# A change to a kernel

A Trainium2 kernel in Tile. Each change is traced through the code before it is run; then its result is given, and at the end why.

## The inputs

From the reference program:

~~~python
D_MODEL = 1024
BATCH = 1
SEQ = 2048
DEPTH = 2
DEC_BATCH = 1
DEC_SEQ = 512
PAST_LEN = 128
GLA_HEADS = 4
GLA_DK = 128
GLA_DV = 128
GLA_KW = GLA_HEADS * GLA_DK
GLA_WIDTH = GLA_HEADS * GLA_DV
GLA_RANK = 16
GLA_TAU = 16.0
GLA_CHUNK = 64
SWA_HEADS = 8
SWA_KV_HEADS = 2
SWA_GROUP = SWA_HEADS // SWA_KV_HEADS
SWA_HD = 64
SWA_WIDTH = SWA_HEADS * SWA_HD
SWA_KVW = SWA_KV_HEADS * SWA_HD
WINDOW = 128
BLOCK = 128
REL_BUCKETS = 32
REL_MAX_DIST = 128
CONV_WIDTH = D_MODEL
CONV_K = 3
DN_ALPHA = (2 * DEPTH) ** 0.25
DN_BETA = (8 * DEPTH) ** -0.25
LN_EPS = 1e-5
NORM_EPS = 1e-6
N_EVEN = (DEPTH + 1) // 2
N_ODD = DEPTH // 2
EVEN_SPLITS = (GLA_KW, GLA_KW, GLA_WIDTH, GLA_WIDTH, 2 * GLA_RANK, SWA_WIDTH, SWA_KVW, SWA_KVW, SWA_WIDTH)
EVEN_IN = sum(EVEN_SPLITS)
EVEN_MIX = GLA_WIDTH + SWA_WIDTH
ODD_IN = 4 * CONV_WIDTH
kernel_name = "hybrid_gla_swa_shortconv_encoder"
_drawn_inputs = setup_inputs
def setup_inputs(seed: int = 0) -> dict:
    key = jax.random.key(seed)
    ks = jax.random.split(key, 20)
    nrm = lambda k, shape, s: jax.random.normal(k, shape, jnp.float32) * s
    return {
        "x_prompt": nrm(ks[0], (BATCH, SEQ, D_MODEL), 1.0),
        "x_sample": nrm(ks[1], (DEC_BATCH, DEC_SEQ, D_MODEL), 1.0),
        "w_in_even": nrm(ks[2], (N_EVEN, D_MODEL, EVEN_IN), D_MODEL ** -0.5),
        "gla_w_up_fwd": nrm(ks[3], (N_EVEN, GLA_RANK, GLA_KW), GLA_RANK ** -0.5),
        "gla_b_fwd": nrm(ks[4], (N_EVEN, GLA_KW), 0.01),
        "gla_w_up_bwd": nrm(ks[5], (N_EVEN, GLA_RANK, GLA_KW), GLA_RANK ** -0.5),
        "gla_b_bwd": nrm(ks[6], (N_EVEN, GLA_KW), 0.01),
        "gla_norm_g": 1.0 + nrm(ks[7], (N_EVEN, GLA_DV), 0.01),
        "swa_sink": nrm(ks[8], (N_EVEN, SWA_HEADS), 0.5),
        "rel_bias": nrm(ks[9], (REL_BUCKETS, SWA_HEADS), 0.5),
        "w_out_even": nrm(ks[10], (N_EVEN, EVEN_MIX, D_MODEL), EVEN_MIX ** -0.5 * DN_BETA),
        "w_in_odd": nrm(ks[11], (N_ODD, D_MODEL, ODD_IN), D_MODEL ** -0.5),
        "conv_w": nrm(ks[12], (N_ODD, CONV_K, CONV_WIDTH), CONV_K ** -0.5),
        "w_out_odd": nrm(ks[13], (N_ODD, CONV_WIDTH, D_MODEL), CONV_WIDTH ** -0.5 * DN_BETA),
        "ln_g": 1.0 + nrm(ks[14], (DEPTH, D_MODEL), 0.01),
        "ln_b": nrm(ks[15], (DEPTH, D_MODEL), 0.01),
    }
def setup_inputs(seed=0):
    import zlib
    import numpy as np
    out = dict(_drawn_inputs(seed))
    spreads = {}
    factors = {'gla_w_up_fwd': 4.976,
     'gla_b_fwd': 26.457,
     'gla_w_up_bwd': 4.897,
     'gla_b_bwd': 24.829,
     'gla_norm_g': 27.114,
     'swa_sink': 64.0,
     'rel_bias': 7.166,
     'ln_g': 3.842,
     'ln_b': 3.696}
    for name, (base, spread) in spreads.items():
        noise = np.random.default_rng([zlib.crc32(name.encode()), seed]).standard_normal(out[name].shape)
        drawn = base * np.exp(spread * noise) if base else spread * noise
        out[name] = jnp.asarray(drawn.astype(out[name].dtype))
    for name, factor in factors.items():
        out[name] = (out[name] * factor).astype(out[name].dtype)
    return out
~~~

## The kernel

This version passes the check below. Parts that the changes do not touch are left out, as marked.

~~~python
import math
import numpy as np
import concourse.bass as bass
import concourse.bacc as bacc
import concourse.tile as tile
from concourse import mybir
from concourse.bass_utils import run_bass_kernel_spmd
F32 = mybir.dt.float32
F32R = mybir.dt.float32r
I32 = mybir.dt.int32
AF = mybir.ActivationFunctionType
ALU = mybir.AluOpType
PSUM = bass.MemoryType.PSUM
D = 1024
# ... lines 15 to 24 left out
def make_layout(i):
# ... lines 26 to 33 left out
    ch = np.concatenate([ka, qa, kb, qb, za, zbp], 1)
# ... lines 35 to 55 left out
    a["sink"] = np.ascontiguousarray(np.broadcast_to(np.asarray(i["swa_sink"])[0], (128, 8)))
    a["relb"] = np.asarray(i["rel_bias"])
    a["ln_g"] = np.asarray(i["ln_g"])
    a["ln_b"] = np.asarray(i["ln_b"])
# ... lines 60 to 63 left out
    for n, s in enumerate(LEVELS):
# ... lines 65 to 68 left out
    large = 8 + (np.log(np.maximum(n, 1) / 8) / np.log(128 / 8) * 8).astype(np.int32)
    bucket = (r > 0) * 16 + np.where(n < 8, n, np.minimum(large, 15))
# ... lines 71 to 74 left out
    a["mline"] = np.ascontiguousarray(np.broadcast_to(np.where(ok, 0.0, NEG).astype(f), (8, 512)))
# ... lines 76 to 82 left out
def mk(t, off, dims):
    b = t[:]
    return bass.AP(b.tensor, b.offset + off, [list(b.ap[0])] + [list(d) for d in dims])
class Model:
    def __init__(self):
        self.clock = dict.fromkeys(("tensor", "vector", "scalar", "gpsimd", "sync"), 0.0)
        self.bus = 0.0
# ... lines 90 to 95 stand in the diff
            return None
        return min((n for n in ring if n not in self.held), key=self.idle)
# ... lines 98 to 103 stand in the diff
        ring = self.rings[tag]
        name = tile.tensor.name
        if old is not None:
            ring.remove(old)
            self.free[name] = self.idle(old)
        ring.append(name)
# ... lines 110 to 116 stand in the diff
            if ins[0].dtype == F32R:
# ... lines 118 to 127 stand in the diff
        for x in outs + ins:
            n = x.tensor.name
            w, by = self.written.get(n, (0.0, ""))
            if by != engine:
                at = max(at, w)
            at = max(at, self.free.get(n, 0.0))
# ... lines 134 to 145 stand in the diff
                self.last = max(self.last, end)
        for x in outs:
            if x.tensor.name not in self.dram:
                self.written[x.tensor.name] = (end, engine)
        for x in ins:
            if x.tensor.name not in self.dram:
                self.used[x.tensor.name] = max(end, self.used.get(x.tensor.name, 0.0))
                self.by[x.tensor.name] = engine
        return end
class Noted:
    def __init__(self, model, name, engine):
        self.model, self.name, self.engine = model, name, engine
    def __getattr__(self, op):
        f = getattr(self.engine, op)
        def call(*a, **k):
            r = f(*a, **k)
            aps = [x for x in a if isinstance(x, bass.AP)]
            if not aps and "out" not in k:
                return r
            outs = [k["out"]] if "out" in k else [aps.pop(0)]
            if "accum_out" in k:
                outs.append(k["accum_out"])
            ins = aps + [x for n, x in k.items() if isinstance(x, bass.AP) and n not in ("out", "accum_out")]
            if op == "matmul":
                ins = [ins[1], ins[0]]
            self.model.note(self.name, op, outs, ins)
            return r
        return call
class Engines:
    def __init__(self, nc, model):
        for n in model.clock:
            setattr(self, n, Noted(model, n, getattr(nc, n)))
class Flow:
    AHEAD = 5.0
    def __init__(self, model):
        self.model = model
        self.n = 0
        self.done = {}
        self.side = []
        self.late = []
    @property
    def t(self):
# ... lines 188 to 198 stand in the diff
            (now if everything or name in one[2] or (name is None and one[0] <= self.t) else keep).append(one)
        self.late = keep
        for one in now:
            one[1]()
    def drain(self):
        while self.late:
            self.flush(True)
    def step(self, s):
        if s[3] is not None:
# ... lines 208 to 213 left out
        self.model.last = 0.0
        try:
            said = next(s[2])
        except StopIteration:
            self.side.remove(s)
            return
        s[0] = max(self.t, self.model.last)
        if isinstance(said, str):
            s[3] = said
        elif isinstance(said, float):
            s[0] += said
        elif said:
            s[0] = max(s[0], self.model.when(said))
    def room(self):
        c = self.model.clock
# ... lines 229 to 235 stand in the diff
    def until(self, key):
        while key not in self.done:
            ready = [s for s in self.side if s[3] is None or s[3] in self.done]
            assert ready or self.late, "nothing leads to " + key
            if not ready:
                self.flush(True)
                continue
            s = min(ready, key=lambda s: s[:2])
            c = self.model.clock
            c["tensor"] = max(c["tensor"], s[0], self.done.get(s[3], 0.0))
            self.flush()
            self.step(s)
        c = self.model.clock
        c["tensor"] = max(c["tensor"], self.done[key])
    def run(self, dense):
        for said in dense:
            if isinstance(said, str):
                self.until(said)
            else:
                self.pump()
        while self.side or self.late:
            self.flush(not self.side)
            if self.side:
                s = min(self.side, key=lambda s: s[:2])
                assert s[3] is None or s[3] in self.done, s[3]
                c = self.model.clock
                c["tensor"] = max(c["tensor"], s[0], self.done.get(s[3], 0.0))
                self.step(s)
class Trunk:
    def __init__(self, tc, nc, I, y_out, ctx):
        self.model = Model()
        self.nc = Engines(nc, self.model)
        self.tc, self.I, self.y_out = tc, I, y_out
        self.flow = Flow(self.model)
        P = lambda name, bufs, **k: ctx.enter_context(tc.tile_pool(name=name, bufs=bufs, **k))
        self.const = P("const", 1)
        self.stp = P("stp", 8)
        self.wp = P("wp", 2)
        self.yp = P("yp", 4)
        self.e2 = P("e2p", 1)
        self.md = P("mdp", 4)
        self.small = P("small", 2)
        self.acc = P("acc", 4, space=PSUM)
        self.psg = P("psg", 1, space=PSUM)
        self.pss = P("pss", 3, space=PSUM)
# ... lines 281 to 295 left out
        self.bias_s = dr("bias_s", (8, 128, 512))
        self.mix_s = dr("mix_s", (NG, 2, 128, 4, 512))
        self.x1_s = dr("x1_s", (T, D))
        self.up_made = False
        self.bst = None
        self.blocks = []
# ... lines 302 to 308 stand in the diff
        while old is not None and any(old in one[2] for one in self.flow.late):
            self.flow.flush(name=old)
        t = pool.tile(list(shape), dt, tag=tag, name=tag, bufs=bufs)
        self.model.alloc(tag, old, t)
        if hold:
            self.model.held.add(t.tensor.name)
        return t
    def drop(self, *tiles):
        self.model.held -= {t.tensor.name for t in tiles}
    def pd(self, shape=(128, 512), dt=F32):
        return self.new(self.acc, shape, dt, "acc", 4)
    def pg(self, shape=(128, 512), dt=F32):
        return self.new(self.psg, shape, dt, "psg", 1)
# ... lines 322 to 358 stand in the diff
        nc.vector.tensor_tensor(lo, raw, hi.bitcast(F32), op=ALU.subtract)
    def dense_ch(self, xh, xl):
        nc = self.nc
        wh, wl = self.weight()
        p = self.pd()
        for k in range(8):
# ... lines 365 to 370 stand in the diff
            nc.tensor.matmul(p[:], wl[:, c], xh(k), start=False, stop=(k == 7))
            if k % 2 and k < 7:
                yield
        return p
    def dense_tok(self, n, tiles, put):
        nc = self.nc
        out = [(self.pd() if i < 4 else self.pw())[:, :n] for i, t in enumerate(tiles)]
        for kc in range(4):
            wh, wl = self.weight()
            ks = [(2 * kc + kk, slice(kk * n, kk * n + n)) for kk in range(2)]
            def high(xh, xl, p):
                for k, c in ks:
                    nc.tensor.matmul(p, xh(k), wh[:, c], start=(k == 0), stop=False)
                    nc.tensor.matmul(p, xl(k), wh[:, c], start=False, stop=False)
                    yield
            def low(xh, p):
                for k, c in ks:
# ... lines 388 to 393 stand in the diff
                    yield
            if kc < 3:
                for (xh, xl), p in zip(tiles, out):
                    low(xh, p)
                    yield
    def log_sig(self, z, out):
        nc = self.nc
        nc.scalar.activation(out, z, AF.Abs)
        nc.scalar.activation(out, out, AF.Exp, scale=-1.0)
        nc.scalar.activation(out, out, AF.Ln, bias=1.0)
        nc.vector.scalar_tensor_tensor(out, z, 0.0, out, op0=ALU.min, op1=ALU.subtract)
    def silu(self, z, out, tile, g=None, then=None):
# ... lines 406 to 410 left out
        def product():
            if g is None:
# ... lines 413 to 418 left out
    def rstd(self, out, var, scale, eps):
        nc = self.nc
        nc.scalar.activation(out, var, AF.Ln, scale=scale, bias=eps)
        nc.scalar.activation(out, out, AF.Exp, scale=-0.5)
    def load(self, n, shape, dt=F32):
        t = self.const.tile(list(shape), dt, name=n)
        self.nc.sync.dma_start(t[:], self.I[n])
        return t
    def setup(self):
        nc, c = self.nc, self.const
# ... lines 429 to 439 left out
    def setup_up(self):
        nc, I = self.nc, self.I
        up = self.new(self.yp, (128, 2, 512), F32R, "y", 4)
# ... lines 443 to 446 left out
        raw = self.e((128, 2, 512), "KK")
        low = self.e((128, 2, 512), "QQ")
        hi = self.e((128, 2, 512), "tA", F32R)
        for d, n in enumerate("bf"):
            nc.sync.dma_start(raw[:, d], I["up_" + n])
        for d in range(2):
            lo = low[:, d]
            nc.scalar.copy(hi[:, d], raw[:, d])
            nc.vector.tensor_tensor(lo, raw[:, d], hi[:, d].bitcast(F32), op=ALU.subtract)
            nc.vector.tensor_scalar(lo, lo, self.hl[:, 1:2], None, op0=ALU.mult)
            nc.vector.scalar_tensor_tensor(up[:, d], hi[:, d].bitcast(F32), self.hl[:, 0:1], lo,
                                           op0=ALU.mult, op1=ALU.add)
# ... lines 459 to 468 stand in the diff
        self.lmask16 = load("m16", (128, 32), I32)
    def setup_bias(self):
        nc, I, c = self.nc, self.I, self.const
        self.setup_late()
        oh = self.e((32, 512), "gb", bufs=2)
        nc.sync.dma_start(oh[:], I["onehot"])
        ml = self.e((8, 512), "gb", bufs=2)
        nc.sync.dma_start(ml[:], I["mline"])
        rb = c.tile([32, 8], F32, name="relb")
        nc.sync.dma_start(rb[:], I["relb"])
# ... lines 479 to 481 left out
        line = self.e((8, 512), "pth", bufs=2)
        nc.vector.tensor_tensor(line[:], p[:8], ml[:], op=ALU.add)
        yield 1.0
        nc.sync.dma_start(self.line_s, line[:])
        yield 6.0
        for h in range(8):
            rows = self.e((128, 512), "ptl", bufs=2)
            nc.sync.dma_start(rows[:], self.line_s[h:h + 1].broadcast_to([128, 512]))
# ... lines 490 to 516 stand in the diff
                lo.append(self.st())
            r = raws.pop(0)
            h, l = hi[-1][:, k % 4], lo[-1][:, k % 4]
            nc.scalar.copy(h, r[:])
# ... lines 521 to 528 stand in the diff
        key = "odd%d" % g
        for gate in gates:
            yield gate
        hi, lo = [], []
# ... lines 533 to 546 stand in the diff
                lo.append(self.st())
            y = raws.pop(0)
            while not self.model.spare("pss", 3):
                yield 0.5
            pt = self.pw((128, 4, 128), hold=True)
            for k in range(4):
                nc.tensor.transpose(pt[:, k], y[:, k * 128:k * 128 + 128], self.ident[:])
# ... lines 554 to 561 stand in the diff
            self.drop(pt)
        self.flow.mark(key)
    def jobs_e1(self):
        I = self.I
        return ([(I["w_tok"][i, kc].rearrange("p k c -> p (k c)"), 672) for i in range(2) for kc in range(4)]
                + [(I["w_ch"][u].rearrange("p k c -> p (k c)"), 1024) for u in range(21)])
    def jobs_out(self, W):
        return [(W[hf, kc].rearrange("p k c -> p (k c)"), 1024) for hf in range(2) for kc in range(4)]
    def jobs_odd(self):
        return [(self.I["w_od"][ct, j].rearrange("p k c -> p (k c)"), 1024) for ct in range(8) for j in range(4)]
    def e1(self, g):
        nc, flow = self.nc, self.flow
        key = "e1_%d" % g
        yield key
        flow.mark("start_" + key)
        fh, fl = self.x[key]
        cs = slice(4 * g, 4 * g + 4)
        tiles = [((lambda k, t=t: fh(k)[:, t * 128:t * 128 + 128]), (lambda k, t=t: fl(k)[:, t * 128:t * 128 + 128]))
                 for t in range(4)]
        gd = self.sm((128, 4, 32), "gd")
        def put_v(t, p):
            v = self.m2()
            nc.scalar.copy(v[:, :336], p)
            flow.defer(lambda: nc.sync.dma_start(self.v_s[4 * g + t, :, :336], v[:, :336]), v)
        def put_r(t, p):
# ... lines 587 to 590 left out
            hi = mk(r, 256, [[192, 2], [1, 64]])
            nc.scalar.copy(hi.bitcast(F32R), pv)
            nc.vector.tensor_tensor(mk(r, 320, [[64, 2], [1, 64]]), pv, hi, op=ALU.subtract)
# ... lines 594 to 617 left out
        for u in range(21):
# ... lines 619 to 638 left out
            elif u < 13:
# ... lines 640 to 642 left out
                hi, lo = self.m2(dt=F32R), self.m2(dt=F32R)
# ... lines 644 to 678 left out
    def gla_load_k(self, c):
        K = self.e((128, 2, 512), "KK")
# ... lines 681 to 683 left out
    def inside(self, c, first, last, ld, K, ahead):
        nc = self.nc
        q, T1 = ld
        Q = self.e((128, 2, 512), "QQ")
# ... lines 688 to 701 left out
        cur, nxt, spare = T1, T2, T3
        base = None
        Sb = self.bst if not last else None
        km = K
        for li, s in enumerate((1, 2, 4, 8, 16, 32, 64)):
# ... lines 707 to 722 left out
            else:
                for h in range(4):
                    for b in range(64 // s):
                        lo, hi = 2 * s * b, 2 * s * b + s
# ... lines 727 to 742 left out
            if s < 16:
                km = self.e((128, 512), "km", bufs=2)
# ... lines 745 to 751 left out
            cur, nxt, spare = (nxt, spare, nxt) if s == 1 else (nxt, cur, cur)
# ... lines 753 to 758 left out
        A = self.e((128, 4, 128), "A")
# ... lines 760 to 825 left out
    def along(self, c, first, last, ld, ahead):
# ... lines 827 to 849 left out
        on = self.e((128, 4, 128), "km", bufs=2)
# ... lines 851 to 863 left out
        def store():
            nc.sync.dma_start(self.mix_s[c // 4, 0, :, :, t:t + 128], heads(ga))
            if c % 4 == 3:
                self.flow.mark("gla%d" % (c // 4), 4.0)
# ... lines 868 to 871 left out
    def gla_stream(self):
        for g in (4, 3, 2, 1, 0):
# ... lines 874 to 876 left out
            cs = list(range(4 * g + 3, 4 * g - 1, -1))
            ld, K = self.gla_load(cs[0]), self.gla_load_k(cs[0])
            nxt = {}
            for i, c in enumerate(cs):
# ... lines 881 to 885 left out
                ld, K = nxt.get(0), nxt.get(1)
# ... lines 887 to 893 left out
            cs = list(range(c0, c1))
            ld = self.along_load(c0, *ends(c0))
            for c in cs:
                yield [ld[0], ld[1], ld[2]]
                def ahead():
                    if c + 1 < c1:
                        nxt[0] = self.along_load(c + 1, *ends(c + 1))
# ... lines 901 to 906 stand in the diff
        w = (k1 - k0) * 128
        t0 = (c - 1 + k0) * 128
        Q = self.e((128, 8, 128), "Q", F32R)
        nc.sync.dma_start(Q[:].bitcast(F32), self.qb_s[c])
        K = [self.e((128, 2, 384), "K%d" % x, F32R) for x in range(2)]
        for x in range(2):
            nc.sync.dma_start(K[x][:, :, :w].bitcast(F32), self.kb_s[x, :, :, t0:t0 + w])
        return Q, K
# ... lines 915 to 917 left out
    def swa_front(self):
        nc = self.nc
        done = self.flow.done
        yield "bias"
        left = set(range(20))
        ready = lambda c: all("done_e1_%d" % (x // 4) in done for x in range(c - 1 + self.span(c)[0], c - 1 + self.span(c)[1]))
        def best():
            can = [c for c in left if ready(c)]
# ... lines 926 to 930 left out
        while left:
            if c is None:
                c = best()
                if c is None:
                    yield 4.0
                    continue
                Q, K = self.swa_load(c)
            left.discard(c)
            yield [Q, *K]
            k0, k1 = self.span(c)
            w = (k1 - k0) * 128
            for kv in range(2):
# ... lines 943 to 949 stand in the diff
                        yield 0.5
                    p = self.pw()
# ... lines 952 to 958 stand in the diff
                    nxt = best()
                    if nxt is not None:
                        Q, K = self.swa_load(nxt)
                nm = self.sm((128, 4), "nm")
                nc.vector.scalar_tensor_tensor(nm[:], mx[:], -1.0, self.nsink[:, hs], op0=ALU.mult, op1=ALU.min)
                es = self.sm((128, 4), "es")
                nc.vector.tensor_tensor(es[:], self.sink[:, hs], nm[:], op=ALU.add)
                yield
                den = self.sm((128, 4), "den")
                for h in range(4):
                    nc.scalar.activation(Pt[:, h, :w], Pt[:, h, :w], AF.Exp, bias=nm[:, h:h + 1],
# ... lines 970 to 974 left out
                nc.vector.tensor_tensor(den[:], den[:], es[:], op=ALU.add)
                nc.vector.reciprocal(den[:], den[:])
                for h in range(4):
                    nc.vector.tensor_scalar(Pt[:, h, :w], Pt[:, h, :w], den[:, h:h + 1], None, op0=ALU.mult)
                    if h == 1:
                        yield
                self.blocks.append((c, kv, Pt))
                Pt = None
                yield
            c = nxt
    def swa_back(self):
        nc = self.nc
        def load(c):
            k0, k1 = self.span(c)
            V = self.e((128, 3, 256), "V", F32R)
            nc.sync.dma_start(V[:, :k1 - k0].bitcast(F32),
                              self.vb_s[c - 1 + k0:c - 1 + k1].rearrange("b p d -> p b d"))
            gb = self.e((128, 4, 128), "gb", bufs=2)
            nc.sync.dma_start(gb[:].rearrange("p h t -> p (h t)"), self.gb_s[c])
            return V, gb, self.e((128, 4, 128), "gb", bufs=2)
        for n in range(40):
            while not self.blocks:
                yield 1.0
            c, kv, Pt = self.blocks[0]
            nk = self.span(c)[1] - self.span(c)[0]
            if kv == 0:
                V, gb, o = load(c)
# ... lines 1002 to 1009 left out
            old = None
            for kb in range(nk):
                while not self.model.spare("pss", 3):
                    yield 0.5
                pt = self.pw((128, 4, 128), hold=True)
                for gq in range(4):
                    nc.tensor.transpose(pt[:, gq], Pt[:, gq, kb * 128:kb * 128 + 128], self.ident[:])
                ph = self.e((128, 512), "pth", F32R, bufs=2)
                pl = self.e((128, 512), "ptl", F32R, bufs=2)
                flat = pt[:].rearrange("p h t -> p (h t)")
                nc.scalar.copy(ph[:], flat)
                if old is not None:
                    value(*old)
                yield
                nc.vector.tensor_tensor(pl[:], flat, ph[:].bitcast(F32), op=ALU.subtract)
                self.drop(pt)
                old = (kb, ph, pl)
                yield
            Pt = None
            self.blocks.pop(0)
            value(*old)
            mine, other = slice(64 * kv, 64 * kv + 64), slice(64 - 64 * kv, 128 - 64 * kv)
            op = o[:].rearrange("p h t -> p (h t)")
            nc.scalar.copy(op[mine], po[other])
            yield
            nc.vector.tensor_tensor(op[mine], po[mine], op[mine], op=ALU.add)
            self.drop(po)
            po = old = None
            if kv == 0:
                continue
            yield [gb]
            nc.gpsimd.tensor_tensor(gb[:], o[:], gb[:], op=ALU.mult)
            t = (c % 4) * 128
            def store(c=c, t=t, gb=gb):
                nc.sync.dma_start(self.mix_s[c // 4, 1, :, :, t:t + 128], gb[:])
# ... lines 1045 to 1050 stand in the diff
        g, b = gb
        st = self.sm((128, 2, 6), "bst")
        for hf in range(2):
            nc.vector.bn_stats(st[:, hf], y[:, hf * 512:hf * 512 + 512])
        mv = self.sm((128, 2), "mv")
        nc.vector.bn_aggr(mv[:], st[:].rearrange("p a b -> p (a b)"))
        self.rstd(mv[:, 1:2], mv[:, 1:2], 1.0, self.eps[:, 0:1])
        yield
        nc.vector.scalar_tensor_tensor(y[:], y[:], mv[:, 0:1], g[:], op0=ALU.subtract, op1=ALU.mult)
# ... lines 1060 to 1067 stand in the diff
        for i, (y, r) in enumerate(zip(ys, rows)):
# ... lines 1069 to 1098 stand in the diff
            yield from self.dense_tok(512, tiles, lambda i, p: half(1, i, p))
            self.normed = key
            self.flow.add(self.norms(ys, rows, gb, dst, key))
            return
        wh = [self.st() for _ in range(2)]
        wl = [self.st() for _ in range(2)]
        for kc in range(4):
            raw = self.new(self.wp, (128, 1024), F32, "ws", 2)
            nc.sync.dma_start(raw[:], W[1, kc].rearrange("p k c -> p (k c)"))
            hi, lo = (t[kc // 2][:, 2 * (kc % 2):2 * (kc % 2) + 2].rearrange("p k c -> p (k c)") for t in (wh, wl))
            nc.scalar.copy(hi, raw[:])
            nc.gpsimd.tensor_tensor(lo, raw[:], hi.bitcast(F32), op=ALU.subtract)
        for i, ((xh, xl), r) in enumerate(zip(tiles, rows)):
            p = self.pd()
            for k in range(8):
                h, l = wh[k // 4][:, k % 4], wl[k // 4][:, k % 4]
# ... lines 1115 to 1119 left out
            half(1, i, p[:])
            self.flow.add(self.norm(ys[i], r, gb, dst))
    def out_even(self, g):
        key = "oe%d" % g
        yield key
        self.flow.mark("start_" + key)
        mh, ml = self.x[key]
        tiles = [((lambda k, t=t: mh(k)[:, t * 128:t * 128 + 128]), (lambda k, t=t: ml(k)[:, t * 128:t * 128 + 128]))
                 for t in range(4)]
        yield from self.out_ln(self.I["w_oe"], tiles, range(4 * g, 4 * g + 4), self.I["x"], 0, self.x1_s, "x1_%d" % g)
    def odd(self, g):
        nc, I, flow = self.nc, self.I, self.flow
        c0, c1 = self.seq(g)
        first, last = 4 * g == c0, 4 * g + 4 == c1
        key = "odd%d" % g
# ... lines 1135 to 1147 left out
        for ct in range(8):
# ... lines 1149 to 1159 left out
            cv = self.m2(hold=True)
            nc.scalar.activation(cv[:], tt[:], AF.Copy, scale=cw(1))
            nc.vector.scalar_tensor_tensor(cv[:, 1:], tt[:, :511], cw(0), cv[:, 1:], op0=ALU.mult, op1=ALU.add)
            nc.vector.scalar_tensor_tensor(cv[:, :511], tt[:, 1:], cw(2), cv[:, :511], op0=ALU.mult, op1=ALU.add)
            if not first:
                nc.vector.scalar_tensor_tensor(cv[:, 0:1], self.halo[0][:, ct:ct + 1], cw(0), cv[:, 0:1],
                                               op0=ALU.mult, op1=ALU.add)
# ... lines 1167 to 1169 left out
            for _ in range(2):
# ... lines 1171 to 1178 left out
            nc.scalar.copy(o, sz[:])
            nc.vector.tensor_tensor(ml[ct // 4][:, ct % 4], sz[:], o.bitcast(F32), op=ALU.subtract)
            self.drop(sz, tt, cv)
            yield
        flow.mark("ch_" + key)
        tiles = [((lambda k, t=t: mh[k // 4][:, k % 4, t * 128:t * 128 + 128]),
                  (lambda k, t=t: ml[k // 4][:, k % 4, t * 128:t * 128 + 128])) for t in range(4 if last else 3)]
        rows = list(range(4 * g, 4 * g + len(tiles)))
        if not first:
            ch, cl_ = self.carry
            _, hs, hc = self.halo
            nc.vector.tensor_tensor(t0[:], t0[:], self.conv[:, :, 2], op=ALU.mult)
            nc.vector.tensor_tensor(hc[:], hc[:], t0[:], op=ALU.add)
            nc.vector.tensor_tensor(hc[:], hc[:], hs[:], op=ALU.mult)
            nc.vector.tensor_copy(ch[:, :, 127], hc[:])
            nc.vector.tensor_tensor(cl_[:, :, 127], hc[:], ch[:, :, 127].bitcast(F32), op=ALU.subtract)
# ... lines 1195 to 1203 stand in the diff
            yield
    def run(self):
        flow, I = self.flow, self.I
        xT = lambda g: (lambda k: I["xT"][g, k // 4, :, k % 4])
        mix = lambda g: (lambda k: self.mix_s[g, k // 4, :, k % 4])
        stages = [("e1", 4), ("e1", 3), ("e1", 2), ("e1", 1), ("oe", 4), ("e1", 0), ("odd", 4), ("oe", 0),
                  ("oe", 1), ("odd", 0), ("oe", 2), ("odd", 1), ("oe", 3), ("odd", 2), ("odd", 3)]
        for what, g in stages:
            if what == "e1":
                self.jobs += self.jobs_e1()
            elif what == "oe":
                self.jobs += self.jobs_out(I["w_oe"])
            else:
# ... lines 1217 to 1239 stand in the diff
        def dense():
            for what, g in stages:
                yield from {"e1": self.e1, "oe": self.out_even, "odd": self.odd}[what](g)
        flow.run(dense())
def build(nc, arrays):
    from contextlib import ExitStack
    I = {n: nc.dram_tensor("in_" + n, a.shape, mybir.dt.from_np(a.dtype), kind="ExternalInput").ap()
         for n, a in arrays.items()}
    y = nc.dram_tensor("out_y", (T, D), F32, kind="ExternalOutput").ap()
    with tile.TileContext(nc) as tc:
        with ExitStack() as ctx:
            trunk = Trunk(tc, nc, I, y, ctx)
            with tc.manual_schedule():
                trunk.run()
def kernel(**inputs):
# ... lines 1255 to 1261 stand in the diff
    return y[None, :SEQ], y[None, SEQ:]
~~~

## The check

Each version is built for the chip and then run in the instruction-level simulator with its race detector on. The run must end, and the outputs must be finite and agree with the reference within bounds. A version can fail by a data race, a semaphore race, a deadlock, NaN or inf, wrong values, a read of memory that it has not written, or a refusal by the build. The simulator fills memory that was never written with NaN and refuses most reads of bytes that still belong to an earlier tile. Tile gives a tile its slot at its first write; tiles of one tag take their slots in the order in which the code first writes them, while other ready work may be reordered; a deadlock over slots is found when the kernel is built.

## Change 1, to the kernel above

~~~diff
--- before.py
+++ after.py
@@ -90,6 +90,7 @@
         self.written, self.used, self.free, self.rings = {}, {}, {}, {}
         self.last = 0.0
         self.by, self.dram, self.held = {}, set(), set()
+        self.pool = []
     def next_free(self, tag, bufs):
         ring = self.rings.setdefault(tag, [])
         if len(ring) < bufs:
@@ -98,6 +99,15 @@
     def spare(self, tag, bufs):
         ring = self.rings.get(tag, [])
         return bufs - len([n for n in ring if n in self.held])
+    def place(self, homes):
+        best = None
+        for home in homes:
+            if self.spare(*home[1:]) > 0:
+                n = self.next_free(*home[1:])
+                at = 0.0 if n is None else self.idle(n)
+                if best is None or at < best[0]:
+                    best = (at, home)
+        return best
     def idle(self, name):
         return max(self.written.get(name, (0.0, ""))[0], self.used.get(name, 0.0))
     def alloc(self, tag, old, tile):
@@ -110,7 +120,7 @@
     def when(self, tiles):
         return max([0.0] + [self.written.get(t.tensor.name, (0.0, ""))[0] for t in tiles])
     def cost(self, engine, op, outs, ins):
-        n = max(x.free_size() for x in outs + (ins if op != "matmul" else []))
+        n = max(x.free_size() for x in outs[:1] + (ins if op != "matmul" else []))
         if engine == "tensor":
             if op == "transpose":
                 return 0.109, 0.25
@@ -118,10 +128,20 @@
                 return n / 2400 + 0.0135, 0.25
             return (0.02 if n <= 32 else n / 600 + 0.011), 0.25
         if engine == "vector":
-            return n / 960 + 0.155, 0.06
+            return n / 960 + (0.155 if len(outs) < 2 else 0.23), 0.06
         if engine == "scalar":
-            return n / 1250 + 0.21, 0.06
-        return n / 480 + 0.3, 0.06
+            return n / 1250 + (0.21 if len(outs) < 2 else 0.4), 0.06
+        return n / 480 + 0.23, 0.06
+    def behind(self, at, op, outs, ins):
+        psum = lambda x: x.tensor.name.startswith(("acc_", "psg_", "pss_"))
+        if any(psum(x) for x in outs + ins) or (len(ins) < 2 and op != "tensor_scalar"):
+            return at
+        for a, b in reversed(self.pool):
+            if a <= at < b:
+                return b
+            if b <= at:
+                break
+        return at
     def note(self, engine, op, outs, ins):
         c = self.clock
         at = c[engine]
@@ -134,12 +154,16 @@
         for x in outs:
             at = max(at, self.used.get(x.tensor.name, 0.0) if self.by.get(x.tensor.name) != engine else 0.0)
         if engine == "sync":
-            c[engine] = at + 0.06
+            c[engine] = at + 0.45
             size = max(x.partition_size() * x.free_size() for x in outs) * 4
-            self.bus = max(self.bus, at) + size / 280e3
-            end = max(at + 2.2, self.bus + 1.6)
+            self.bus = max(self.bus, at + 0.45) + size / 280e3
+            end = max(at + 3.6, self.bus + 1.8)
         else:
             cost, more = self.cost(engine, op, outs, ins)
+            if engine == "vector":
+                at = self.behind(at, op, outs, ins)
+            elif engine == "gpsimd":
+                self.pool = self.pool[-12:] + [(at, at + cost)]
             c[engine] = at + cost
             end = at + cost + more
             if engine != "tensor":
@@ -188,11 +212,13 @@
         return self.model.clock["tensor"]
     def mark(self, key, dt=0.0):
         self.done[key] = self.t + dt
-    def add(self, gen, ready=0.0):
-        self.side.append([self.t + ready, self.n, gen, None])
+    def add(self, gen, ready=0.0, first=False):
+        self.side.append([self.t + ready, self.n, gen, None, not first])
         self.n += 1
     def defer(self, fn, *tiles):
         self.late.append((self.model.when(tiles), fn, {t.tensor.name for t in tiles}))
+    def at(self, time, fn):
+        self.late.append((time, fn, set()))
     def flush(self, everything=False, name=None):
         now, keep = [], []
         for one in self.late:
@@ -229,7 +255,7 @@
         return c["vector"] <= self.t + self.AHEAD and c["scalar"] <= self.t + self.AHEAD - 1.5
     def pump(self):
         self.flush()
-        for s in sorted(self.side, key=lambda s: s[:2]):
+        for s in sorted(self.side, key=lambda s: (s[4], s[0], s[1])):
             if s[0] <= self.t and self.room():
                 self.step(s)
         self.flush()
@@ -302,7 +328,10 @@
         self.x = {}
         self.sf = None
         self.normed = None
-        self.jobs, self.raws, self.cooked = [], [], []
+        self.jobs, self.raws, self.cooked, self.coming = [], [], [], []
+        self.large = [(self.yp, "y", 4)]
+        self.half = [(self.md, "pr", 3)]
+        self.mids = [(self.md, "md", 4)]
         self.model.dram = {x.tensor.name for x in list(vars(self).values()) + list(I.values()) if isinstance(x, bass.AP)}
     def new(self, pool, shape, dt, tag, bufs, hold=False):
         old = self.model.next_free(tag, bufs)
@@ -322,37 +351,54 @@
     def pw(self, shape=(128, 512), dt=F32, hold=False):
         return self.new(self.pss, shape, dt, "pss", 3, hold)
     def m2(self, shape=(128, 512), dt=F32, hold=False):
-        return self.new(self.md, shape, dt, "md", 4, hold)
+        return self.take(self.mids, shape, dt, hold)
     def e(self, shape, tag, dt=F32, bufs=1):
         return self.new(self.e2, shape, dt, tag, bufs)
     def sm(self, shape, tag, dt=F32):
         return self.new(self.small, shape, dt, tag, 2)
+    def free_at(self, homes):
+        best = self.model.place(homes)
+        return float("inf") if best is None else best[0]
+    def take(self, homes, shape, dt=F32, hold=True):
+        pool, tag, bufs = self.model.place(homes)[1]
+        return self.new(pool, shape, dt, tag, bufs, hold)
     def fetch(self):
         if self.jobs:
             src, n = self.jobs.pop(0)
             raw = self.new(self.wp, (128, 1024), F32, "ws", 2)[:, :n]
             self.nc.sync.dma_start(raw, src)
             self.raws.append((raw, n))
+    def fetch_soon(self):
+        todo = [1]
+        def go():
+            if todo:
+                todo.pop()
+                self.coming.remove(go)
+                self.fetch()
+        self.coming.append(go)
+        old = self.model.next_free("ws", 2)
+        self.flow.at(self.model.idle(old), go)
     def cook(self):
         nc = self.nc
         if not self.raws:
-            self.fetch()
+            if self.coming:
+                self.coming[0]()
+            else:
+                self.fetch()
         if self.raws:
             raw, n = self.raws.pop(0)
-            hi = self.new(self.wp, (128, 1024), F32R, "wh", 2)[:, :n]
+            hi = self.new(self.wp, (128, 1024), F32R, "wh", 3)[:, :n]
             lo = self.new(self.wp, (128, 1024), F32R, "wl", 2)[:, :n]
             nc.scalar.copy(hi, raw)
             for o in range(0, n, n // 4):
                 c = slice(o, o + n // 4)
                 nc.gpsimd.tensor_tensor(lo[:, c], raw[:, c], hi[:, c].bitcast(F32), op=ALU.subtract)
             self.cooked.append((hi, lo))
-            self.fetch()
+            self.fetch_soon()
     def weight(self):
-        if not self.cooked:
+        while len(self.cooked) < 2 and (self.jobs or self.raws or self.coming):
             self.cook()
-        w = self.cooked.pop(0)
-        self.cook()
-        return w
+        return self.cooked.pop(0)
     def split(self, raw, hi, lo):
         nc = self.nc
         nc.scalar.copy(hi, raw)
@@ -365,6 +411,8 @@
             c = slice(k * 128, k * 128 + 128)
             nc.tensor.matmul(p[:], wh[:, c], xh(k), start=(k == 0), stop=False)
             nc.tensor.matmul(p[:], wh[:, c], xl(k), start=False, stop=False)
+            if k == 3:
+                self.cook()
             yield
         for k in range(8):
             c = slice(k * 128, k * 128 + 128)
@@ -388,6 +436,8 @@
                     nc.tensor.matmul(p, xh(k), wl[:, c], start=False, stop=(k == 7))
             for i, ((xh, xl), p) in enumerate(zip(tiles, out)):
                 yield from high(xh, xl, p)
+                if i == 1:
+                    self.cook()
                 if kc == 3:
                     low(xh, p)
                     put(i, p)
@@ -459,10 +509,18 @@
         nc.sync.dma_start(self.up_s, up[:].bitcast(F32))
         return up
     def setup_late(self):
-        nc, c = self.nc, self.const
+        nc, c, I = self.nc, self.const, self.I
         load = self.load
         self.lmask = load("lmask", (128, 4, 32), I32)
         self.conv = load("conv", (128, 8, 3))
+        self.ln = []
+        for layer in range(2):
+            pair = []
+            for n in ("ln_g", "ln_b"):
+                t = c.tile([128, D], F32, name="%s%d" % (n, layer))
+                nc.sync.dma_start(t[:], I[n][layer:layer + 1].broadcast_to([128, D]))
+                pair.append(t)
+            self.ln.append(pair)
         self.sink = load("sink", (128, 8))
         self.nsink = c.tile([128, 8], F32, name="nsink")
         nc.vector.tensor_scalar(self.nsink[:], self.sink[:], -1.0, None, op0=ALU.mult)
@@ -490,27 +548,32 @@
             yield [rows]
             nc.sync.dma_start(self.bias_s[h], rows[:])
             yield 2.0
-        self.bias = c.tile([128, 8, 384], F32, name="bias")
         b = self.bias_s
         yield 6.0
-        nc.sync.dma_start(self.bias[:], bass.AP(b.tensor, b.offset + 127, [[511, 128], [65536, 8], [1, 384]]))
+        self.bias = [self.new(self.e2, (128, 4, 384), F32, "P", 4, True) for _ in range(2)]
+        for i, t in enumerate(self.bias):
+            nc.sync.dma_start(t[:], bass.AP(b.tensor, b.offset + 127 + i * 262144, [[511, 128], [65536, 4], [1, 384]]))
         self.flow.mark("bias", 8.0)
     def st(self):
         return self.new(self.stp, (128, 4, 512), F32R, "st", 8)
-    def prep(self, key, src, gates):
+    def prep(self, key, src, gates, homes=None):
         nc = self.nc
         for g in gates:
             yield g
         hi, lo = [], []
         self.x[key] = ((lambda k: hi[k // 4][:, k % 4]), (lambda k: lo[k // 4][:, k % 4]))
         raws = []
-        def get(k):
-            r = self.new(self.md, (128, 512), F32, "pr", 2, True)
-            nc.sync.dma_start(r[:], src(k))
-            raws.append(r)
-        get(0)
-        get(1)
+        homes = homes or self.half
+        todo = list(range(8))
+        def get():
+            while todo and (not raws or (len(raws) < 8 and self.free_at(homes) <= self.flow.t)):
+                r = self.take(homes, (128, 512))
+                nc.sync.dma_start(r[:], src(todo.pop(0)))
+                raws.append(r)
+        get()
+        yield
         for k in range(8):
+            get()
             yield raws[:1]
             if k % 4 == 0:
                 hi.append(self.st())
@@ -521,8 +584,7 @@
             yield
             nc.vector.tensor_tensor(l, r[:], h.bitcast(F32), op=ALU.subtract)
             self.drop(r)
-            if k < 6:
-                get(k + 2)
+            get()
         self.flow.mark(key)
     def prep_odd(self, g, gates):
         nc = self.nc
@@ -533,14 +595,16 @@
         self.x[key] = ((lambda k: hi[k // 4][:, k % 4]), (lambda k: lo[k // 4][:, k % 4]))
         jobs = [(hf, t) for hf in range(2) for t in range(4)]
         raws = []
-        def get(hf, t):
-            r = (4 * g + t) * 128
-            y = self.new(self.md, (128, 512), F32, "pr", 2, True)
-            nc.sync.dma_start(y[:], self.x1_s[r:r + 128, hf * 512:hf * 512 + 512])
-            raws.append(y)
-        get(*jobs[0])
-        get(*jobs[1])
-        for i, (hf, t) in enumerate(jobs):
+        todo = list(jobs)
+        def get():
+            while todo and (not raws or (len(raws) < 6 and self.free_at(self.half) <= self.flow.t)):
+                hf, t = todo.pop(0)
+                r = (4 * g + t) * 128
+                y = self.take(self.half, (128, 512))
+                nc.sync.dma_start(y[:], self.x1_s[r:r + 128, hf * 512:hf * 512 + 512])
+                raws.append(y)
+        for hf, t in jobs:
+            get()
             yield raws[:1]
             if t == 0:
                 hi.append(self.st())
@@ -554,8 +618,7 @@
             self.drop(y)
             yield
             o, l = (x[hf][:, :, t * 128:t * 128 + 128] for x in (hi, lo))
-            if i < 6:
-                get(*jobs[i + 2])
+            get()
             nc.scalar.copy(o, pt[:])
             yield
             nc.vector.tensor_tensor(l, pt[:], o.bitcast(F32), op=ALU.subtract)
@@ -901,6 +964,8 @@
                 yield from self.along(c, *ends(c), ld, ahead)
                 ld = nxt.pop(0, None)
             self.sf = None
+        self.large += [(self.e2, n, 1) for n in ("tA", "QQ", "KK")]
+        self.mids += [(self.e2, "km", 2), (self.e2, "S", 2), (self.e2, "v", 1), (self.e2, "qn", 1), (self.e2, "A", 1)]
     def swa_load(self, c):
         nc = self.nc
         k0, k1 = self.span(c)
@@ -943,7 +1008,7 @@
                 while len(self.blocks) >= 2:
                     yield 1.0
                 hs = slice(4 * kv, 4 * kv + 4)
-                Pt = self.e((128, 4, 384), "P", bufs=2)
+                Pt = self.e((128, 4, 384), "P", bufs=4)
                 mx = self.sm((128, 4), "mx")
                 for h in range(4):
                     while not self.model.spare("pss", 3):
@@ -952,7 +1017,7 @@
                     nc.tensor.matmul(p[:, :w], Q[:, 4 * kv + h], K[0][:, kv, :w], start=True, stop=False)
                     nc.tensor.matmul(p[:, :w], Q[:, 4 * kv + h], K[1][:, kv, :w], start=False, stop=True)
                     nc.vector.tensor_tensor_reduce(out=Pt[:, h, :w], in0=p[:, :w],
-                                                   in1=self.bias[:, 4 * kv + h, k0 * 128:k1 * 128], scale=1.0,
+                                                   in1=self.bias[kv][:, h, k0 * 128:k1 * 128], scale=1.0,
                                                    scalar=NEG, op0=ALU.add, op1=ALU.max, accum_out=mx[:, h:h + 1])
                     yield
                 if kv:
@@ -1045,6 +1110,9 @@
                 self.flow.mark("swa_%d" % c, 4.0)
             self.flow.defer(store, gb)
             V = gb = o = None
+        self.drop(*self.bias)
+        self.large += [(self.e2, "P", 4), (self.e2, "Q", 1)]
+        self.half += [(self.e2, "pth", 2), (self.e2, "ptl", 2), (self.e2, "gb", 2)]
         self.flow.mark("swa_all")
     def norm(self, y, r, gb, dst, key=None):
         nc = self.nc
@@ -1060,8 +1128,9 @@
         nc.vector.scalar_tensor_tensor(y[:], y[:], mv[:, 1:2], b[:], op0=ALU.mult, op1=ALU.add)
         def store():
             nc.sync.dma_start(dst[r * 128:r * 128 + 128], y[:])
+            self.drop(y)
             if key:
-                self.flow.mark(key, 4.0)
+                self.flow.mark(key, 5.0)
         self.flow.defer(store, y)
         yield
     def norms(self, ys, rows, gb, dst, key):
@@ -1069,30 +1138,26 @@
             yield from self.norm(y, r, gb, dst, key if i == len(ys) - 1 else None)
     def out_ln(self, W, tiles, rows, res, layer, dst, key, end=False):
         nc = self.nc
-        ys, gb = [], []
+        ys, gb = [], self.ln[layer]
         def residuals():
-            if self.normed:
-                yield self.normed
-            for n, src in (("lnf", "ln_g"), ("lnb", "ln_b")):
-                t = self.e((128, D), n)
-                nc.sync.dma_start(t[:], self.I[src][layer:layer + 1].broadcast_to([128, D]))
-                gb.append(t)
-            for r in rows:
-                y = self.new(self.yp, (128, D), F32, "y", 4) if len(ys) < 4 else self.e((128, D), "KK")
+            for i, r in enumerate(rows):
+                while self.free_at(self.large) > self.flow.t:
+                    if self.free_at(self.large) == float("inf"):
+                        yield self.normed
+                    yield 0.5
+                y = self.take(self.large, (128, D))
                 nc.sync.dma_start(y[:], res[r * 128:r * 128 + 128])
                 ys.append(y)
-            self.flow.mark("res_" + key)
-            yield
-        self.flow.add(residuals(), 10.0)
+                self.flow.mark("res_%s_%d" % (key, i))
+                yield
+        self.flow.add(residuals(), 1.0, True)
         def half(hf, i, p):
             y = ys[i]
             c = slice(hf * 512, hf * 512 + 512)
             nc.vector.scalar_tensor_tensor(y[:, c], y[:, c], ALPHA, p, op0=ALU.mult, op1=ALU.add)
-        waited = []
         def first(i, p):
-            if not waited:
-                self.flow.until("res_" + key)
-                waited.append(1)
+            if len(ys) <= i:
+                self.flow.until("res_%s_%d" % (key, i))
             half(0, i, p)
         yield from self.dense_tok(512, tiles, first)
         if not end:
@@ -1195,9 +1260,11 @@
             tiles.append(((lambda k: ch[:, k]), (lambda k: cl_[:, k])))
             rows.append(4 * g - 1)
         yield from self.out_ln(I["w_oo"], tiles, rows, self.x1_s, 1, self.y_out, "y_%d" % g, g == 3)
+        if not first:
+            self.drop(ch, cl_)
         if not last:
             self.halo = (tl, sl, cl)
-            self.carry = [self.e((128, 8, 128), n, F32R, b) for n, b in (("Q", 1), ("P", 2))]
+            self.carry = [self.take(self.large, (128, 8, 128), F32R) for _ in range(2)]
             for dst, m in zip(self.carry, (mh, ml)):
                 for hf in range(2):
                     nc.vector.tensor_copy(dst[:, 4 * hf:4 * hf + 4], m[hf][:, :, 384:512].bitcast(F32))
@@ -1217,23 +1284,26 @@
                 self.jobs += self.jobs_odd() + (self.jobs_out(I["w_oo"])[:4] if g == 3 else self.jobs_out(I["w_oo"]))
         mixed = lambda g: ["gla%d" % g] + ["swa_%d" % c for c in range(4 * g, 4 * g + 4)]
         self.fetch()
-        first = self.prep("e1_4", xT(4), [])
+        def begin(k):
+            if k == 2:
+                self.fetch()
+            return xT(4)(k)
+        first = self.prep("e1_4", begin, [], self.half + self.mids + [(self.e2, "pth", 2)])
         next(first)
-        self.fetch()
         self.setup()
         for n, _ in enumerate(first):
-            if n == 0:
+            if n in (0, 6):
                 self.cook()
         flow.add(self.setup_bias(), 20.0)
-        flow.add(self.prep("e1_3", xT(3), ["start_e1_4"]), 60.0)
-        flow.add(self.prep("e1_2", xT(2), ["start_e1_3"]), 150.0)
-        flow.add(self.prep("e1_1", xT(1), ["start_e1_2"]), 150.0)
-        flow.add(self.prep("oe4", mix(4), ["start_e1_1"] + mixed(4)))
-        flow.add(self.prep("e1_0", xT(0), ["start_oe4"]))
-        flow.add(self.prep_odd(4, ["start_e1_0", "x1_4"]))
+        flow.add(self.prep("e1_3", xT(3), ["start_e1_4"]), 60.0, True)
+        flow.add(self.prep("e1_2", xT(2), ["start_e1_3"]), 150.0, True)
+        flow.add(self.prep("e1_1", xT(1), ["start_e1_2"]), 150.0, True)
+        flow.add(self.prep("oe4", mix(4), ["start_e1_1"] + mixed(4)), 0.0, True)
+        flow.add(self.prep("e1_0", xT(0), ["start_oe4"]), 0.0, True)
+        flow.add(self.prep_odd(4, ["start_e1_0", "x1_4"]), 0.0, True)
         for g in range(4):
-            flow.add(self.prep("oe%d" % g, mix(g), [("ch_odd4", "start_oe0", "ch_odd0", "ch_odd1")[g]] + mixed(g)))
-            flow.add(self.prep_odd(g, [("start_oe1", "start_oe2", "start_oe3", "ch_odd2")[g], "x1_%d" % g, "swa_all"]))
+            flow.add(self.prep("oe%d" % g, mix(g), [("ch_odd4", "start_oe0", "ch_odd0", "ch_odd1")[g]] + mixed(g)), 0.0, True)
+            flow.add(self.prep_odd(g, [("start_oe1", "start_oe2", "start_oe3", "ch_odd2")[g], "x1_%d" % g, "swa_all"]), 0.0, True)
         flow.add(self.gla_stream())
         flow.add(self.swa_front())
         flow.add(self.swa_back())
@@ -1255,7 +1325,7 @@
     arrays = make_layout(inputs)
     j = np.arange(128)[:, None] % 32
     arrays["m16"] = (j // 16 == np.arange(32)[None, :] // 16).astype(np.int32)
-    nc = bacc.Bacc("TRN2", target_bir_lowering=False, num_devices=1)
+    nc = bacc.Bacc("TRN2", target_bir_lowering=False, num_devices=1, dynamic_dma_scratch_size=2048)
     build(nc, arrays)
     r = run_bass_kernel_spmd(nc, [{"in_" + n: a for n, a in arrays.items()}], core_ids=[0])
     y = r.results[0]["out_y"]
~~~

### Trace

1. The diff, hunk by hunk.
- `Model.pool`, `place`, `cost`, `behind`, `note`: slot choice among tags and new time estimates; trace order only.
- `Flow.add(first)`, `at`, `pump`: ordering of side generators and timed calls.
- `Trunk.__init__`: homes `large` ("y",4), `half` ("pr",3), `mids` ("md",4).
- `m2`, `take`, `free_at`, `fetch_soon`, `cook`, `weight`: "wh" 2→3 bufs; "ws" loads deferred.
- `dense_ch`, `dense_tok`: `cook()` moves into the matmul loop.
- `setup_late`: four const tiles [128,1024] f32 replace "lnf", "lnb".
- `setup_bias`: bias moves from const to two held "P" tiles [128,4,384].
- `prep`, `prep_odd`: more loads in flight, taken from `half`.
- End of `gla_stream`: its tags join `large` and `mids`.
- `swa_front`: "P" bufs 2→4; `self.bias[kv]`.
- End of `swa_back`: bias dropped; tags join `large` and `half`.
- `norm`: `drop(y)` in `store`; mark delay 5.0.
- `out_ln`: y from `large`; one mark per row.
- `odd`: carry from `large`, dropped after `out_ln`.
- `run`, `kernel`: priorities, `begin`, `dynamic_dma_scratch_size=2048`.

2. Does SBUF still fit? Changes per partition:
- "wh": +4096.
- "pr": +2048.
- ln: +16384 −8192.
- bias const: −12288.
- "P": 2×6144 → 4×6144, +12288.

The net is +14336 bytes. The Trainium skill ("SBUF — State Buffer") reserves 16 KiB for the descriptor scratch; going from 16384 to 2048 frees 14336 bytes, so the two cancel to the byte. No borrowed tag grows. y and carry need 4096, and "tA", "QQ", "KK", "Q" are 4096 and "P" is 6144. Tiles of [128,512] f32 need 2048, and "km", "A", "pth", "ptl", "gb" are 2048. The shapes of "S", "v", "qn" and of the `m2` tiles in `odd` beyond the defaults are left out. The scratch holds rings for GpSimd-issued DMAs, and every printed DMA is `nc.sync.dma_start`.

3. Is the bias read at the right address? `bias_s` is (8,128,512), so the head stride is 65536 and 4 heads are 262144 elements. Tile 1 starts at 262144+127, which is head 4. Its last element is 262271+127·511+3·65536+383 = 524159, below 524288. The old index `4*kv+h` equals `bias[kv][:, h]`. `swa_front` reads the tiles only after `yield "bias"`, and that mark follows both DMAs.

4. Can `Pt` starve in "P"? The bias holds 2 of 4 slots, and `next_free` skips names in `held`. `while len(self.blocks) >= 2` admits a new `Pt` only with at most one block outstanding. `blocks.pop(0)` follows the last transpose of that `Pt`. Two slots therefore rotate as before. `drop(*self.bias)` comes after all 40 blocks, when every bias read has been traced.

5. Does a new weight tile claim a slot whose readers come later in the trace?
- Startup: `fetch` loads W0, `begin(2)` loads W1, and cooks at n=0 and n=6 give `cooked`=[W0,W1].
- `dense_tok`, kc=0: `weight()` pops W0. At i==1 `cook` makes W2, so "wh" holds {W0,W1,W2}, which fits 3.
- "wl" has 2 slots holding W0 and W1, so `lo` of W2 is a third tile. At that point `low(xh, p)`, the only reader of `wl` of W0, has not been traced: for kc<3 it stands after the loop over i.

6. Does the "wl" count of step 5 hold, and what follows?
- In the passing code `weight()` popped Wn and cooked W(n+1) at once, so two were live.
- The new `weight()` runs `while len(self.cooked) < 2 ...: self.cook()` and then pops. At entry `cooked` has 2, after the pop 1 (W(n+1), both halves already written), and the mid-loop `cook()` adds W(n+2).
- Live `lo` tiles at that moment are Wn, W(n+1) and W(n+2), against `"wl", 2`.
- The GpSimd write `lo[:, c]` of W2 must wait for the release of W0's `wl`, which follows the `low` matmuls traced later.

7. Is that wait a cycle? The run is under `tc.manual_schedule()`, so each queue is traced in code order.
- GpSimd stalls at the W2 subtract until TensorE finishes `low` on W0.
- Those matmuls follow `high` for i=2,3 on TensorE, and they need `xh`, `xl`, and both halves of W0, all written earlier.
- Between them come yields where `pump` traces side work. A side GpSimd instruction queues behind the stalled subtract. A side matmul or transpose traced before `low` that depends on it would close TensorE → GpSimd → TensorE.
- In the first stage's `dense_tok` only `setup_bias` and `prep` can run in the window. Their printed ops are on sync, scalar and vector, and `prep`'s `st()` tiles need no GpSimd.
- At kc=3 `low` from i=1 on also follows the cook.

8. Is the wait expressible at all? Tile gives W2's `lo` a slot at its first write, and writes of one tag keep code order. The slot frees only when all accessors of W0's `wl` are done. With the write standing before those accessors, a schedule that keeps trace order reaches the write with no free "wl" slot. `dense_ch` has the same shape: `cook()` at k==3 of the high loop, with all eight `wl[:, c]` matmuls after it. The extra buffer went to "wh" only, which covers the ScalarE copy.

9. Do later windows close the cycle?
- `swa_back` has `nc.gpsimd.tensor_tensor(gb[:], o[:], gb[:])`, whose tiles are "gb" (2 bufs). Its consumers are a deferred store and the next `load`, which takes both "gb" slots.
- The next block's `o` is written by ScalarE and waits on that GpSimd op and its store. `Pt` transposes do not depend on it directly.
- A new kv==0 block writes `o` only after `nk` rounds of two yields each, so it needs many pumps.
- The window in `dense_ch` runs from k=3 to the last `wl` matmul, about 8 yields. ScalarE stalled on `o` would block later `ph` copies that feed `value` matmuls in the same window.
- Whether `inside`, `along` and `silu` use GpSimd is left out.
- Across more than 200 weights with three side streams interleaved, such an ordering is possible, but no printed line forces it.

10. Remaining places.
- `fetch_soon`: `go` runs once through `todo`. The "ws" slot it takes had its readers traced in `cook`, and jobs pop in order.
- `residuals`: y is held until `store` traces its DMA. The first `out_ln` has 4 free "y" slots, so `yield self.normed` never yields None with an empty ring. `odd` 0 to 3 need a fifth y or carry tiles, and these stages are gated on `swa_all` through `prep_odd`; the end of `swa_back` adds five slots to `large` before that mark.
- Carry: taken with a hold and dropped after `out_ln` has traced its matmuls.
- `self.ln`: set in `setup_bias` before stage oe4.
- x1 reads: the `x1_g` mark is set in the last `store`, and the residual loads come in `odd(g)` after `prep_odd`'s gate.
- The first `prep` uses "pth" with bufs 2, the same as its other users.

11. Weighing. Space, bias addressing, holds and x1 ordering close on printed lines. The riskiest new access is the GpSimd write of W(n+2)'s `lo` into a two-slot tag before the reads of Wn. It occurs on every weight, starting at kc=0 of the first `dense_tok`. It is a pure cross-engine wait only if no dependent TensorE work falls in any window. `Model.alloc` records `free` from readers already traced, so the planner does not see the later `wl` reads. The forecast is a deadlock over the "wl" slots found at build, with a pass as the main alternative.

Verdict before the run: it deadlocks (chance of passing: 42 in 100).

### Result

The version deadlocked.

~~~text
DeadlockException: Deadlock detected!
Tile ws_19052 (needed by I-19053, InstDMACopy from kernel.py::185) is waiting for a slot of tag 'ws' (without tag= or offset=, a tile's tag is its name) of pool 'wp' (bufs=2); all of that tag's slots are held by ws_18978, ws_19009.
Tile wl_19044 (needed by I-19046, InstTensorTensor from kernel.py::185) is waiting for a slot of tag 'wl' (without tag= or offset=, a tile's tag is its name) of pool 'wp' (bufs=2); all of that tag's slots are held by wl_18970, wl_19000.
If the tiles on a line above must be live at the same time, raise bufs= for their tag or give some of them another tag.
  line 1329, in kernel: build(nc, arrays)
  line 1319, in build: with tile.TileContext(nc) as tc:
~~~

## Trying a fix

Steps 5, 6 and 8 found it: wl_19044 is the third live `lo`, while wl_18970 and wl_19000 fill "wl". The "ws" line likely follows, since its raw tiles await the stalled subtracts. Only `hi` has a third buffer, so `lo` must be written after Wn's low matmuls, in both dense loops.

~~~diff
--- before.py
+++ after.py
@@ -330,4 +330,5 @@
         self.normed = None
         self.jobs, self.raws, self.cooked, self.coming = [], [], [], []
+        self.warm = []
         self.large = [(self.yp, "y", 4)]
         self.half = [(self.md, "pr", 3)]
@@ -379,6 +380,7 @@
         old = self.model.next_free("ws", 2)
         self.flow.at(self.model.idle(old), go)
-    def cook(self):
-        nc = self.nc
+    def heat(self):
+        if self.warm:
+            return
         if not self.raws:
             if self.coming:
@@ -389,6 +391,12 @@
             raw, n = self.raws.pop(0)
             hi = self.new(self.wp, (128, 1024), F32R, "wh", 3)[:, :n]
+            self.nc.scalar.copy(hi, raw)
+            self.warm.append((raw, n, hi))
+    def cook(self):
+        nc = self.nc
+        self.heat()
+        if self.warm:
+            raw, n, hi = self.warm.pop(0)
             lo = self.new(self.wp, (128, 1024), F32R, "wl", 2)[:, :n]
-            nc.scalar.copy(hi, raw)
             for o in range(0, n, n // 4):
                 c = slice(o, o + n // 4)
@@ -413,5 +421,5 @@
             nc.tensor.matmul(p[:], wh[:, c], xl(k), start=False, stop=False)
             if k == 3:
-                self.cook()
+                self.heat()
             yield
         for k in range(8):
@@ -420,4 +428,5 @@
             if k % 2 and k < 7:
                 yield
+        self.cook()
         return p
     def dense_tok(self, n, tiles, put):
@@ -438,5 +447,5 @@
                 yield from high(xh, xl, p)
                 if i == 1:
-                    self.cook()
+                    self.heat()
                 if kc == 3:
                     low(xh, p)
@@ -447,4 +456,5 @@
                     low(xh, p)
                     yield
+            self.cook()
     def log_sig(self, z, out):
         nc = self.nc
~~~

At the mid-loop copy "wh" holds three tiles in three slots. When the new `lo` is written, all readers of Wn have been traced and "wl" needs two. Raw, warm and pending loads still total two, and each load follows the subtract that frees its slot. No buffer is added, so the space total stands. The main risk is a second fault in the borrowed tags or in left-out lines, hidden so far; a pass is more likely than not. Chance of passing: 69 in 100.

The patched version passed the check.

The pass confirms that writing `lo` after Wn's low matmuls, in both dense loops, removes the deadlock. It does not name the edge that closed the cycle, nor test the `hi` split and the later `lo` apart; the patched version was not run on a chip. The patch cures the fault. It keeps the early `hi` copy with three "wh" slots, and gives up the GpSimd subtract and the call of `fetch_soon` inside the matmul loop.

## Why change 1 failed

A tile's write must not be placed ahead of the reads that free its slot when work those reads depend on can be queued behind that write, or behind another instruction that waits for it. The low matmuls, traced after `self.cook()`, are those reads. The edge that closed the cycle is not named; likely it is side work traced in between. Apart from startup, the earlier kernel cooked only inside `weight()`, after the previous weight's readers were traced, so two `lo` tiles were enough.

On a chip. The build stops while the instructions are being ordered, so no program exists and nothing reaches a chip.

The trace in hindsight. Step 6 decided it, and its count holds.

Step 10 cleared `fetch_soon` because the "ws" readers were already traced, but missed that they include the stalled subtract. Steps 7 and 9 rested partly on left-out lines and looked for a closing edge, which stays unnamed. They followed only what queues behind the stalled GpSimd subtract. The "ws" load that waits for that subtract stands in the sync queue, so a side load traced after it waits too, and so does TensorE work that needs that load. Step 7 was therefore wrong to treat side work with no GpSimd instruction as harmless. Ids near 19000 suggest that many earlier windows resolved, so step 8's missing slot alone likely did not stop the build. Step 2 left some shapes open; the patched version keeps the same bufs, bias tiles and homes, and its pass supports steps 2 to 4. No second fault showed.

To carry over. When a prefetch is deepened or moved into the consuming loop, count for every tag it allocates the tiles whose readers are still untraced at that point, and compare with that tag's bufs. Where a write must wait for later-traced readers, follow the wait to that instruction's inputs and to the loads that need their slots.
